# A change to a kernel

A Trainium2 kernel in raw Bass. Each change is traced through the code before it is run; then its result is given, and at the end why.

## The inputs

From the reference program:

~~~python
D_MODEL = 1024
BATCH = 1
SEQ = 512
DEPTH = 1
N_HEADS = 8
HEAD_DIM = 64
V_DIM = 2 * HEAD_DIM
ROPE_THETA = 10000.0
Q_BLOCK = 128
SSM_GROUP = 16
SSM_GROUPS = 32
SSM_WIDTH = SSM_GROUP * SSM_GROUPS
SSM_STATE = 64
DT_MIN = 0.001
DT_MAX = 0.1
D_FF = 2816
CONV_WIDTH = 3
EPS = 1e-6
QK_COLS = N_HEADS * 2 * HEAD_DIM
V_COLS = N_HEADS * V_DIM
GATE_COLS = 2 * D_MODEL
IN_COLS = 2 * QK_COLS + V_COLS + SSM_WIDTH + GATE_COLS
N_ATTN_HEADS = 8
ATTN_WIDTH = N_ATTN_HEADS * HEAD_DIM
DILATED_PATTERNS = ((128, 1), (512, 4), (2048, 16))
SPAN = 128
MAX_DILATION = 16
PAD_MULT = MAX_DILATION * SPAN
LRU_WIDTH = D_MODEL // 2
N_LRU_BLOCKS = 8
LRU_BLOCK = LRU_WIDTH // N_LRU_BLOCKS
CONV_WIDTH_2 = 4
LRU_C = 8.0
MIX_WIDTH = ATTN_WIDTH + LRU_WIDTH
IN_WIDTH = 3 * ATTN_WIDTH + 2 * LRU_WIDTH
D_FF_2 = 4 * D_MODEL
NORM_EPS = 1e-6
_drawn_inputs = setup_inputs
def setup_inputs(seed=0):
    out = dict(first_inputs(seed))
    for name, value in second_inputs(seed + 1).items():
        if name != "x":
            out[name + "_2"] = value
    return out
def setup_inputs(seed=0):
    import zlib
    import numpy as np
    out = dict(_drawn_inputs(seed))
    spreads = {}
    factors = {'q_norm_gain': 4.401,
     'k_norm_gain': 5.575,
     'lambda_q1': 64.0,
     'subln_gain': 3.762,
     'ssm_a_re': 64.0,
     'ssm_a_im': 32.296,
     'ssm_log_dt': 34.336,
     'ssm_b_re': 45.744,
     'ssm_b_im': 46.008,
     'ssm_c_re': 45.88,
     'ssm_c_im': 45.752,
     'b_glu': 49.986,
     'norm2_gain': 3.644,
     'conv_b': 3.052,
     'b_rgate_2': 64.0,
     'b_igate_2': 64.0,
     'mix_norm_pre_2': 7.285,
     'mix_norm_post_2': 8.0,
     'mlp_norm_pre_2': 8.0,
     'mlp_norm_post_2': 8.0,
     'conv_b_2': 8.0}
    for name, (base, spread) in spreads.items():
        noise = np.random.default_rng([zlib.crc32(name.encode()), seed]).standard_normal(out[name].shape)
        drawn = base * np.exp(spread * noise) if base else spread * noise
        out[name] = __import__('jax').numpy.asarray(drawn.astype(out[name].dtype))
    for name, factor in factors.items():
        out[name] = (out[name] * factor).astype(out[name].dtype)
    return out
~~~

## The kernel

This version passes the check below. Parts that the changes do not touch are left out, as marked.

~~~python
from contextlib import ExitStack
import concourse.bass as bass
from concourse import mybir
P = 128
T = 512
D = 1024
KT = D // P
HEADS = 8
QB = T // P
FF1 = 2816 // P
FF2 = 4096 // P
SSM_T = 512 // P
LANE_T = 2048 // P
PAIRS = 4
LRU_T = 512 // P
CHUNK = 8
STEP = 8
NCH = T // STEP
GRP = 16
EPS = 1e-6
LAM_INIT = 0.8 - 0.6
TWO_PI = 6.283185307179586
RING = 4
BIG = 12582912.0
# ... lines 25 to 27 left out
ALU = mybir.AluOpType
ACT = mybir.ActivationFunctionType
AX = mybir.AxisListType
C_ID, C_ONES, C_BLK, C_ROT, C_MULT, C_EPS, C_EPS64, C_HPI = 0, 128, 256, 384, 512, 1024, 1025, 1026
N_CONST = 1028
M_ID, M_TRI, M_UNI = 0, 128, 256
N_MASK = 256 + 512
PARAMS = {}
# ... lines 36 to 42 left out
N_PARAM = _at
def chunks_of(tiles):
    return [(a, min(a + CHUNK, tiles)) for a in range(0, tiles, CHUNK)]
def ffn_order(tiles):
    n = len(chunks_of(tiles))
    out = [("up", 0)]
    for c in range(1, n):
        out += [("up", c), ("down", c - 1)]
    return out + [("down", n - 1)]
# ... lines 52 to 70 left out
UNITS = unit_order()
UNIT = {name: n for n, name in enumerate(UNITS)}
TILE = {}
TILES_AFTER = []
# ... lines 75 to 84 left out
SPLIT = {}
# ... lines 86 to 90 left out
GR_AT = [[], [0], [1], [], [2, 3]]
SRC = {}
# ... lines 93 to 97 left out
(L_DT, L_Z, L_TH, L_N, L_R, L_MAG, L_TANH, L_S, L_C, L_SIN, L_CM1, L_COS, L_NR, L_NI, L_CR, L_CI,
 L_T1, L_T2, L_T3, L_C2, L_S2, L_C4, L_S4, L_M8) = range(24)
PI_1, PI_2, PI_3 = 6.28125, 0.0019350051879882812, 3.0199159795074593e-07
def aux_order():
    x, y, s = [("stat", 1), "lam", "kt"], [], []
    for name in ("bt", ("er", 0), ("er", 1), "e", "y"):
        s += [(name, 0), (name, 1)]
    for h in range(HEADS + 2):
        g = h - 1
        if 0 <= g < HEADS:
            x.append(("vt", g))
            s += [("s", g, 0), ("s", g, 1)]
        if h >= 2:
            y.append(("pv", h - 2))
        if 0 <= g < HEADS:
            s += [("t", g, 0), ("t", g, 1)]
        if h < HEADS:
            x.append(("ssq_k", h))
            y.append(("rot_k", h))
        if h >= 2:
            x.append(("ssq_o", h - 2))
        if 0 <= g < HEADS:
            s += [("s", g, 2), ("s", g, 3)]
        if h < HEADS:
            x.append(("ssq_q", h))
            y.append(("rot_q", h))
        if 0 <= g < HEADS:
            s += [("t", g, 2), ("t", g, 3)]
    x += [("stat", 2), ("stat", 3)]
    for t in range(LRU_T):
        x.append(("rg", t))
        y.append(("ig", t))
    for j in range(PAIRS + 1):
        if j > 0:
            for i in (0, 2):
                s += [("p", j - 1, i), ("p", j - 1, i + 1), ("t2", j - 1, i), ("t2", j - 1, i + 1)]
            y.append(("pv2", j - 1))
        if j < PAIRS:
            x.append(("vt2", j))
    x += [("stat", n) for n in (4, 5, 6)]
    return x, y, s
EXPS = {name: n for n, name in enumerate(u for u in aux_order()[2] if u[0] in ("s", "p"))}
XUSE, YUSE, SUSE = ({name: n for n, name in enumerate(names)} for names in aux_order())
def build(nc, weights, x_dram, consts, rope, masks, params, ssm_b, ssm_c, lru_w, out):
    with ExitStack() as ctx:
        def sb(name, shape, dt=F32, scope=ctx):
            return scope.enter_context(nc.sbuf_tensor(name, shape, dt))
        def sem(name):
            return ctx.enter_context(nc.semaphore(name))
        w_raw = sb("w_raw", [P, RING, KT, P])
        w_hi = sb("w_hi", [P, RING, KT, P], F32R)
        w_lo = sb("w_lo", [P, RING, KT, P], F32R)
# ... lines 150 to 157 left out
        rstd = sb("rstd", [P, T])
        lam_t = sb("lam_t", [P, 8])
        lcf = sb("lcf", [P, 8, LRU_T])
        with ExitStack() as first:
            gates = sb("gates", [P, 16, T], scope=first)
            y5 = sb("y5", [P, SSM_T, T], scope=first)
            with ExitStack() as s:
                gt = sb("gt", [P, 2, LANE_T, STEP + 1, GRP], scope=s)
                toep = sb("toep", [P, 2 * LANE_T, P], scope=s)
                e_sb = sb("e_sb", [P, 2, LANE_T, P], scope=s)
                lane = sb("lane", [P, 24, LANE_T], scope=s)
                pw = sb("pw", [P, 2, STEP + 1, LANE_T], scope=s)
                m16 = sb("m16", [P, GRP], scope=s)
                skip = sb("skip", [P, SSM_T, GRP], scope=s)
            with ExitStack() as s:
                rtab = sb("rtab", [P, 2, T], scope=s)
                kq_raw = sb("kq_raw", [P, 2, T], scope=s)
                kq_rs = sb("kq_rs", [P, 3, T], scope=s)
                rope_a = sb("rope_a", [P, 2, T], scope=s)
                kk = sb("kk", [P, 2, T], scope=s)
                qq = sb("qq", [P, 2, T], scope=s)
                v_raw = sb("v_raw", [P, T], scope=s)
                vv = sb("vv", [P, 2, QB, P], scope=s)
                pr = sb("pr", [P, 2, 2, T], scope=s)
                pa = sb("pa", [P, 2, T], scope=s)
                pt = sb("pt", [P, QB, T], scope=s)
                soft = sb("soft", [P, 2, 8], scope=s)
            mix_hi = sb("mix_hi", [P, KT, T], F32R, scope=first)
            mix_lo = sb("mix_lo", [P, KT, T], F32R, scope=first)
        with ExitStack() as s:
            act_hi = sb("act_hi", [P, 2, CHUNK, T], F32R, scope=s)
            act_lo = sb("act_lo", [P, 2, CHUNK, T], F32R, scope=s)
            cnv = sb("cnv", [P, 2, 2, T], scope=s)
            hsrc = sb("hsrc", [P, 2, T], scope=s)
            cu = sb("cu", [P, 2, T], scope=s)
        acc = sb("acc", [P, KT, T])
        with ExitStack() as s:
            mx2_hi = sb("mx2_hi", [P, KT, T], F32R, scope=s)
            mx2_lo = sb("mx2_lo", [P, KT, T], F32R, scope=s)
# ... lines 197 to 232 left out
        u_dram, y_dram = (nc.dram_tensor(n, (2 * LANE_T, GRP, STEP, NCH), F32).ap() for n in ("u_dram", "y_dram"))
        k_dram = nc.dram_tensor("k_dram", (2 * LANE_T, GRP, P), F32).ap()
        def mix(m):
            return gates[:, 8 + m]
        def psum(name, shape):
            return ctx.enter_context(nc.psum_tensor(name, shape, F32))
        pg = [psum(f"pg{b}", [P, T]) for b in range(2)]
        px, py = psum("px", [P, T]), psum("py", [P, T])
        ps = [psum(f"ps{b}", [P, 2, T]) for b in range(2)]
        w_landed = [sem(f"w_landed{s}") for s in range(RING)]
        hi_done = sem("hi_done")
        lo_in = [sem(f"lo_in{s}") for s in range(RING)]
        tile_done = sem("tile_done")
        pg_free = [sem(f"pg_free{b}") for b in range(2)]
        px_full, px_free = sem("px_full"), sem("px_free")
        py_full, py_free = sem("py_full"), sem("py_free")
        ps_full, ps_free = sem("ps_full"), [sem(f"ps_free{b}") for b in range(2)]
        src_done, xhi_done, xlo_done = sem("src_done"), sem("xhi_done"), sem("xlo_done")
        x_landed = [sem(f"x_landed{n}") for n in range(4)]
        m_landed = sem("m_landed")
        c_landed, p_landed, s_landed, r_landed, l_landed, x2_landed = (
            sem(n) for n in ("c_landed", "p_landed", "s_landed", "r_landed", "l_landed", "x2_landed"))
        stored = sem("stored")
        sq_done, sq_read, rstd_ready = sem("sq_done"), sem("sq_read"), sem("rstd_ready")
        sq5_read, gained = sem("sq5_read"), sem("gained")
        lane_act, lane_dve, lam_dve = sem("lane_act"), sem("lane_dve"), sem("lam_dve")
        e_made, g_made, scanned, states, toep_zero, kt_made = (
            sem(n) for n in ("e_made", "g_made", "scanned", "states", "toep_zero", "kt_made"))
        u_out, u_in, k_out, k_in, y_out, y_in = (sem(n) for n in ("u_out", "u_in", "k_out", "k_in", "y_out", "y_in"))
        gelu_done = sem("gelu_done")
        act_c, dve_c = sem("act_c"), sem("dve_c")
        roped, maxed, combed, o_sq, o_done = (sem(n) for n in ("roped", "maxed", "combed", "o_sq", "o_done"))
        rs_k, rs_q, rs_o = sem("rs_k"), sem("rs_q"), sem("rs_o")
        cnv_act, silu_done, res_done, fin_done = sem("cnv_act"), sem("silu_done"), sem("res_done"), sem("fin_done")
        fin_mul, fin_pool = sem("fin_mul"), sem("fin_pool")
        xc_act, xc_done, la_done, tt_dve, tt_act, lru_h = (sem(n) for n in ("xc_act", "xc_done", "la_done", "tt_dve", "tt_act", "lru_h"))
        pv2_hi, cnv_done, gelu2_done, acc_done = sem("pv2_hi"), sem("cnv_done"), sem("gelu2_done"), sem("acc_done")
        ident = cst[:, C_ID:C_ID + P]
        ones = cst[:, C_ONES:C_ONES + P]
        block_ones = cst[:, C_BLK:C_BLK + P]
        rotate = cst[:, C_ROT:C_ROT + P]
        mult = cst[:, C_MULT:C_MULT + T]
        ident_b = msk[:, M_ID:M_ID + P]
        def par(name, i=0):
            a, w = PARAMS[name]
            return prm[:, a + i:a + i + 1]
        def pars(name):
            a, w = PARAMS[name]
            return prm[:, a:a + w]
        def cc(i):
            return cst[:, i:i + 1]
        def evacuated(eng, name):
            eng.wait_ge(pg_free[TILE[name] % 2], TILE[name] // 2 + 1)
        def px_read(eng, name):
            eng.wait_ge(px_free, XUSE[name] + 1)
        def py_read(eng, name):
            eng.wait_ge(py_free, YUSE[name] + 1)
        def ps_read(eng, name):
            eng.wait_ge(ps_free[SUSE[name] % 2], SUSE[name] // 2 + 1)
        def ps_ready(eng, name):
            eng.wait_ge(ps_full, SUSE[name] + 1)
            return ps[SUSE[name] % 2]
        block = ctx.enter_context(nc.Block())
        @block.sync
        def _(sp):
            for n in range(4):
                sp.dma_start(hid[:, 2 * n:2 * n + 2], x_dram[:, 2 * n:2 * n + 2]).then_inc(x_landed[n], 16)
            def weights_to(u):
                sp.dma_start(w_raw[:, u], weights[u].rearrange("p (k m) -> p k m", k=KT)).then_inc(w_landed[u], 16)
            sp.dma_start(cst[:], consts).then_inc(c_landed, 16)
            weights_to(0)
            sp.dma_start(prm[:], params).then_inc(p_landed, 16)
            weights_to(1)
            sp.dma_start(msk_raw, masks).then_inc(m_landed, 16)
            sp.dma_start(b_in[:], ssm_b).then_inc(s_landed, 16)
            sp.dma_start(c_in[:], ssm_c).then_inc(s_landed, 16)
            weights_to(2)
            weights_to(3)
            def next_weights(u):
                sp.wait_ge(lo_in[u % RING], 16 * (u // RING))
                sp.dma_start(w_raw[:, u % RING], weights[u].rearrange("p (k m) -> p k m", k=KT))\
                    .then_inc(w_landed[u % RING], 16)
            for u in range(RING, 2 * RING):
                next_weights(u)
            for t in range(SSM_T):
                evacuated(sp, ("u", t))
                sp.dma_start(u_dram.rearrange("g i s c -> (g i) (s c)")[P * t:P * t + P], hid[:, t]).then_inc(u_out, 16)
                if t < 3:
                    next_weights(2 * RING + t)
            sp.wait_ge(u_out, 16 * SSM_T)
            for r in range(STEP):
                sp.dma_start(u_rows[GRP * r:GRP * r + GRP], u_dram[:, :, STEP - 1 - r, :].rearrange("g i c -> i g c"))\
                    .then_inc(u_in, 16)
            for u in range(2 * RING + 3, 20):
                next_weights(u)
            sp.wait_ge(kt_made, 1)
            sp.dma_start(k_dram.rearrange("(s j) i m -> (j i) s m", j=STEP), kt).then_inc(k_out, 16)
            sp.wait_ge(toep_zero, 1)
            sp.wait_ge(k_out, 16)
            for r in range(STEP):
                sp.dma_start(toep[GRP * r:GRP * r + GRP, :, GRP * (STEP - 1 - r):P],
                             k_dram[:, :, 0:GRP * (r + 1)].rearrange("g i m -> i g m")).then_inc(k_in, 16)
            for u in (20, 21):
                next_weights(u)
            ps_read(sp, ("y", 0))
            ps_read(sp, ("y", 1))
            for r in range(STEP):
                sp.dma_start(y_dram[:, :, r, :].rearrange("g i c -> i g c"), y_rows[GRP * r:GRP * r + GRP]).then_inc(y_out, 16)
            sp.wait_ge(y_out, 16 * STEP)
            for t in range(SSM_T):
                sp.dma_start(hid[:, t], y_dram.rearrange("g i s c -> (g i) (s c)")[P * t:P * t + P]).then_inc(y_in, 16)
            for u in range(22, 24):
                next_weights(u)
            full = len(UNITS) // RING
            with sp.Fori(24 // RING, full) as r:
                for s in range(RING):
                    sp.wait_ge(lo_in[s], r * 16)
                    sp.dma_start(w_raw[:, s], weights[r * RING + s].rearrange("p (k m) -> p k m", k=KT))\
                        .then_inc(w_landed[s], 16)
            for u in range(full * RING, len(UNITS)):
                next_weights(u)
            for k in range(KT):
                sp.wait_ge(fin_pool if k % 2 else fin_done, k // 2 + 1)
                sp.dma_start(out[:, k], hid[:, k]).then_inc(stored, 16)
            sp.wait_ge(stored, 16 * KT)
        @block.gpsimd
        def _(pool):
            def lo(u, s):
                pool.wait_ge(hi_done, u + 1)
                pool.dma_start(w_lo[:, s], w_raw[:, s], accum_op=ALU.add).then_inc(lo_in[s], 16)
            for v in range(16):
                lo(v, v % RING)
            pool.wait_ge(g_made, 1)
            pool.memset(toep[:], 0.0).then_inc(toep_zero, 1)
            for v in range(16, len(UNITS)):
                lo(v, v % RING)
            for m in range(1, KT, 2):
                pool.wait_ge(fin_mul, m + 1)
                pool.tensor_tensor(hid[:, m], hid[:, m], acc[:, m], ALU.add).then_inc(fin_pool, 1)
        @block.tensor
        def _(pe):
            def tile(u, o, xh, xl, first_split=None, ks=range(KT), off=0, ahead_of=None):
                s, bank = u % RING, pg[o % 2]
                pe.wait_ge(lo_in[s], 16 * (u // RING + 1))
                if o >= 2:
                    pe.wait_ge(pg_free[o % 2], o // 2)
                ks = list(ks)
                for n, k in enumerate(ks):
                    if ahead_of is not None:
                        ahead_of(k)
                    if first_split is not None:
                        pe.wait_ge(xlo_done, first_split + n + 1)
                    wh, wl = w_hi[:, s, off + k, :], w_lo[:, s, off + k, :]
                    pe.matmul(bank[:], wh, xh(k), start=n == 0, stop=False)
                    pe.matmul(bank[:], wh, xl(k), start=False, stop=False)
                    last = pe.matmul(bank[:], wl, xh(k), start=False, stop=n == len(ks) - 1)
                last.then_inc(tile_done, 1)
            def named(name, xh, xl, **kw):
                tile(UNIT[name], TILE[name], xh, xl, **kw)
            def model(t_hi, t_lo):
                return (lambda k: t_hi[:, k]), (lambda k: t_lo[:, k])
            XH, XL = model(x_hi, x_lo)
            def x_use(name):
                if XUSE[name] > 0:
                    pe.wait_ge(px_free, XUSE[name])
            def y_use(name):
                if YUSE[name] > 0:
                    pe.wait_ge(py_free, YUSE[name])
            def s_use(name):
                n = SUSE[name]
                if n >= 2:
                    pe.wait_ge(ps_free[n % 2], n // 2)
                return ps[n % 2]
            def statistic(n):
                x_use(("stat", n))
                pe.wait_ge(sq_read, (KT - 2) * (n if n < 5 else n - 1))
                pe.matmul(px[:], ones, sq_sum[:], start=True, stop=False)
                pe.wait_ge(sq_done, KT * n)
                pe.matmul(px[:], ones, sqr[:, (KT - 1) % 2], start=False, stop=True).then_inc(px_full, 1)
            def stat5(k):
                if k == 0:
                    x_use(("stat", 5))
                pe.wait_ge(sq_done, KT * 4 + k + 1)
                pe.matmul(px[:], ones, sqr[:, k % 2], start=k == 0, stop=k == KT - 1)\
                    .then_inc(px_full if k == KT - 1 else sq5_read, 1)
# ... lines 418 to 420 left out
            pe.wait_ge(lam_dve, 1)
            pe.matmul(px[:, 0:2], ones, lam_t[:, 0:2], start=True, stop=True).then_inc(px_full, 1)
            def input_turns():
                pe.wait_ge(s_landed, 32)
                for r in range(2):
                    bank = s_use(("bt", r))
                    for t in range(SSM_T):
                        last = pe.transpose(bank[:, 0, P * t:P * t + P], b_in[:, t, r, :], ident)
                    last.then_inc(ps_full, 1)
            def flat(bank):
                return bank[:].rearrange("p a t -> p (a t)")
            def into_turns(half):
                for r in range(2):
                    bank = flat(s_use((("er", half), r)))
                    pe.wait_ge(e_made, r + 1)
                    for n in range(LANE_T // 2):
                        last = pe.transpose(bank[:, P * n:P * n + P], e_lane[:, r, LANE_T // 2 * half + n, :], ident)
                    last.then_inc(ps_full, 1)
            def chunk_inputs():
                ps_read(pe, (("er", 1), 0))
                ps_read(pe, (("er", 1), 1))
                pe.wait_ge(u_in, 16 * STEP)
                for r in range(2):
                    bank = flat(s_use(("e", r)))
                    for n in range(LANE_T):
                        for h in range(2):
                            last = pe.matmul(bank[64 * h:64 * h + 64, NCH * n:NCH * n + NCH],
                                             e_sb[:, r, n, 64 * h:64 * h + 64], u_rows[:, 2 * n + h, :], start=True, stop=True)
                    last.then_inc(ps_full, 1)
            def kernels():
                x_use("kt")
                pe.wait_ge(g_made, 1)
                for t in range(SSM_T):
                    for r in range(2):
                        for q in range(4):
                            n = 4 * t + q
                            last = pe.matmul(px[32 * q:32 * q + 32, P * t:P * t + P], b_lane[:, r, 32 * n:32 * n + 32],
                                             gt[:, r, n, 0:STEP, :].rearrange("p d c -> p (d c)"), start=r == 0, stop=r == 1)
                last.then_inc(px_full, 1)
# ... lines 460 to 485 left out
            def scores(h, i):
                bank, w = s_use(("s", h, i)), P * (i + 1)
                pe.wait_ge(roped, 2 * h + 2)
                for c in range(2):
                    r = slice(64 * c, 64 * c + 64)
                    pe.matmul(bank[:, c, 0:w], qq[r, h % 2, P * i:P * i + P], kk[r, h % 2, 0:w], start=True, stop=False)
                for c in range(2):
                    last = pe.matmul(bank[:, c, P * i:w], ident_b, msk[:, M_TRI:M_TRI + P], start=False, stop=True)
                last.then_inc(ps_full, 1)
            def turn(h, i):
                bank = s_use(("t", h, i))
                pe.wait_ge(combed, 4 * h + i + 1)
                for j in range(i + 1):
                    last = pe.transpose(bank[:, 0, P * j:P * j + P], pa[:, i % 2, P * j:P * j + P], ident)
                last.then_inc(ps_full, 1)
            def kq_sums(h, name, n):
                x_use(("ssq_" + name, h))
                evacuated(pe, (name, h))
                pe.matmul(px[:], block_ones, kq_sq[n], start=True, stop=True).then_inc(px_full, 1)
                y_use(("rot_" + name, h))
                pe.matmul(py[:], rotate, kq_raw[:, n], start=True, stop=True).then_inc(py_full, 1)
            def glu(m):
                tile(UNIT[("glu", m // 2)], TILE[("glu", m)], XH, XL, first_split=SPLIT["g"] if m == 0 else None,
                     ks=range(4), off=4 * (m % 2))
            for h in range(HEADS + 2):
                g = h - 1
                attends = 0 <= g < HEADS
                if h < HEADS:
                    named(("k", h), XH, XL)
                if attends:
                    x_use(("vt", g))
                    evacuated(pe, ("v", g))
                    for j in range(QB):
                        last = pe.transpose(px[:, P * j:P * j + P], v_raw[:, P * j:P * j + P], ident)
                    last.then_inc(px_full, 1)
                    scores(g, 0)
                    scores(g, 1)
                if h == HEADS + 1:
                    glu(2)
                if h >= 2:
                    y_use(("pv", h - 2))
                    px_read(pe, ("vt", h - 2))
                    ps_read(pe, ("t", h - 2, 2))
                    ps_read(pe, ("t", h - 2, 3))
                    for j in range(QB):
                        last = pe.matmul(py[:, P * j:T], vv[:, h % 2, j, :], pt[:, j, P * j:T],
                                         start=j == 0, stop=j == QB - 1)
                    last.then_inc(py_full, 1)
                if h < HEADS:
                    named(("q", h), XH, XL)
# ... lines 536 to 542 left out
                if h >= 2:
                    x_use(("ssq_o", h - 2))
                    pe.wait_ge(o_sq, h - 1)
                    pe.matmul(px[:], ones, kq_sq[2], start=True, stop=True).then_inc(px_full, 1)
                if attends:
                    scores(g, 2)
# ... lines 549 to 563 left out
            MH, ML = model(mix_hi, mix_lo)
# ... lines 565 to 583 left out
            def lru_gate(t):
                for c, (bank, use, full, name) in enumerate(((px, x_use, px_full, "rg"), (py, y_use, py_full, "ig"))):
                    use((name, t))
                    if c == 0:
                        pe.wait_ge(xc_done, 3 * t + 3)
                        pe.wait_ge(l_landed, 16)
                    pe.matmul(bank[:], lru_b[:, c, t], xc[:, t], start=True, stop=True).then_inc(full, 1)
            for t in range(LRU_T):
                named(("xr", t), XH, XL, first_split=SPLIT["norm3"] if t == 0 else None)
                if t > 0:
                    lru_gate(t - 1)
            def scores2(j, i):
                bank, w = s_use(("p", j, i)), P * (i + 1)
                for c in range(2):
                    r = slice(64 * c, 64 * c + 64)
                    pe.matmul(bank[:, c, 0:w], qq2[r, j % 2, P * i:P * i + P], kk2[r, j % 2, 0:w], start=True, stop=False)
                for c in range(2):
                    last = pe.matmul(bank[:, c, 0:w], ident_b, msk[:, M_UNI + T - w:M_UNI + T], start=False, stop=True)
                last.then_inc(ps_full, 1)
            def turn2(j, i):
                bank = s_use(("t2", j, i))
                pe.wait_ge(combed, 4 * (HEADS + j) + i + 1)
                for c in range(2):
                    for b in range(i + 1):
                        last = pe.transpose(bank[:, c, P * b:P * b + P], pr2[:, i % 2, c, P * b:P * b + P], ident)
                last.then_inc(ps_full, 1)
            def values2(j, i):
                if i == 0:
                    y_use(("pv2", j))
                ps_read(pe, ("t2", j, i))
                for b in range(i + 1):
                    for c in range(2):
                        r = slice(64 * c, 64 * c + 64)
                        last = pe.matmul(py[r, P * i:P * i + P], vv2[:, b, r], pt2[:, i % 2, c, b, :],
                                         start=b == 0, stop=b == i)
                if i == QB - 1:
                    last.then_inc(py_full, 1)
            for j in range(PAIRS + 1):
                g = j - 1
# ... lines 623 to 662 left out
            def last_pair(k):
                if k >= 4:
                    pe.wait_ge(xlo_done, SPLIT["rec"] + k - 3)
                if k == 3:
                    py_read(pe, ("pv2", PAIRS - 1))
# ... lines 668 to 672 left out
        def _(act):
            sent = {}
            def put(ins, s):
                ins.then_inc(s, 1)
                sent[s.name] = sent.get(s.name, 0) + 1
                return sent[s.name]
            def hi(u):
                if u >= len(UNITS):
                    return
                s = u % RING
                act.wait_ge(w_landed[s], 16 * (u // RING + 1))
                if u >= RING:
                    act.wait_ge(tile_done, TILES_AFTER[u - RING])
                act.activation(w_hi[:, s], w_raw[:, s], ACT.Copy)
                put(act.activation(w_lo[:, s], w_raw[:, s], ACT.Copy, scale=-1.0), hi_done)
            def ahead(name):
                hi(UNIT[name] + RING - 1)
            def done(name):
                act.wait_ge(tile_done, TILE[name] + 1)
                return pg[TILE[name] % 2][:]
            def free(ins, name):
                ins.then_inc(pg_free[TILE[name] % 2], 1)
            def px_ready(name):
                act.wait_ge(px_full, XUSE[name] + 1)
            def py_ready(name):
                act.wait_ge(py_full, YUSE[name] + 1)
            def split_hi(group, k, dst, src):
                act.wait_ge(src_done, SRC[group] + k + 1)
                put(act.activation(dst, src, ACT.Copy), xhi_done)
            def square(n, k, src):
                if k >= 2 and n == 5:
                    act.wait_ge(sq5_read, k - 1)
                elif k >= 2:
                    act.wait_ge(sq_read, (KT - 2) * (n - 1 if n < 5 else n - 2) + max(1, k - 2))
                elif n > 1:
                    act.wait_ge(px_full, XUSE[("stat", n - 1)] + 1)
                put(act.activation(sqr[:, k % 2], src, ACT.Square), sq_done)
            def ln_and_exp():
                act.preload_act_table_set("natural_log_exp_and_others")
            def inverse_root(n, dst, power=-0.5):
                if n > 1:
                    ln_and_exp()
                px_ready(("stat", n))
                act.activation(dst[:], px[:], ACT.Ln, bias=cc(C_EPS), scale=1.0 / D).then_inc(px_free, 1)
                px_read(act, ("stat", n))
                put(act.activation(dst[:], dst[:], ACT.Exp, scale=power), rstd_ready)
# ... lines 719 to 752 left out
            def gate(g):
                ahead(("gate", g))
                free(act.activation(gates[:, g], done(("gate", g)), ACT.Sigmoid), ("gate", g))
            for g in range(16):
# ... lines 757 to 768 left out
                if g == 13:
                    for h in range(2):
                        bank = ps_ready(act, ("y", h))[:].rearrange("p a t -> p (a t)")
                        act.activation(y_rows.rearrange("p (n h) c -> p h n c", h=2)[:, h],
                                       bank.rearrange("p (n c) -> p n c", c=NCH), ACT.Copy)\
                            .then_inc(ps_free[SUSE[("y", h)] % 2], 1)
            act.dma_start(rtab[:], rope).then_inc(r_landed, 16)
            act.wait_ge(y_in, 16 * SSM_T)
            for t in range(SSM_T):
                put(act.activation(y5[:, t].rearrange("p (c s) -> p s c", s=STEP), hid[:, t].rearrange("p (s c) -> p s c", c=NCH),
                                   ACT.Gelu_apprx_tanh), gelu_done)
            def exps(use, dst, w, i, negmax, sums):
                act.wait_ge(maxed, EXPS[use] + 1)
                bank = ps_ready(act, use)
                for c in range(2):
                    kw = {"accum_out": sums[:, i % 2, 2 + c:3 + c]} if sums is not None else {}
                    ins = act.activation(dst[:, c, 0:w], bank[:, c, 0:w], ACT.Exp, bias=negmax[:, i % 2, c:c + 1], **kw)
                    ins.then_inc(ps_free[SUSE[use] % 2] if c else act_c, 1)
            def exps1(h, i):
                if 4 * h + i >= 2:
                    act.wait_ge(combed, 4 * h + i - 1)
                exps(("s", h, i), pr[:, i % 2], P * (i + 1), i, soft, soft)
            def turned(h, i):
                w = P * (i + 1)
                bank = ps_ready(act, ("t", h, i))
                act.activation(pt[:, 0:i + 1, P * i:w], bank[:, 0, 0:w].rearrange("p (j q) -> p j q", q=P), ACT.Copy)\
                    .then_inc(ps_free[SUSE[("t", h, i)] % 2], 1)
            def kq_out(h, name, n, gain):
                ahead((name, h))
                a = done((name, h))
                if h > 0:
                    act.wait_ge(roped, 2 * h - 1 + n)
                act.activation(kq_sq[n], a, ACT.Square)
                free(act.activation(kq_raw[:, n], a, ACT.Copy, scale=par(gain)), (name, h))
            def head_root(use, n, eps, scale, ready):
                px_ready(use)
                act.activation(kq_rs[:, n], px[:], ACT.Ln, bias=cc(eps), scale=scale).then_inc(px_free, 1)
                px_read(act, use)
                put(act.activation(kq_rs[:, n], kq_rs[:, n], ACT.Exp, scale=-0.5), ready)
            def glu(m):
                if m % 2 == 0:
                    ahead(("glu", m // 2))
                a = done(("glu", m))
                if m >= 2:
                    act.wait_ge(src_done, SRC["s"] + m - 1)
                free(act.activation(sqr[:, m % 2], a, ACT.Sigmoid, bias=par("b_glu", m)), ("glu", m))
            ln_and_exp()
            for h in range(HEADS + 2):
# ... lines 817 to 832 left out
                if h >= 2:
                    py_ready(("pv", h - 2))
                    put(act.activation(kq_sq[2], py[:], ACT.Square), o_sq)
                    act.activation(hid[:, h - 2], py[:], ACT.Copy).then_inc(py_free, 1)
                if h < HEADS:
                    kq_out(h, "q", 1, "qg")
# ... lines 839 to 912 left out
            def lru_gate(t):
                px_ready(("rg", t))
                act.activation(ra[:, t], px[:], ACT.Sigmoid, bias=par("b_r", t)).then_inc(px_free, 1)
                py_ready(("ig", t))
                act.activation(ii[:, t], py[:], ACT.Sigmoid, bias=par("b_i", t)).then_inc(py_free, 1)
            for t in range(LRU_T):
                ahead(("xr", t))
# ... lines 920 to 924 left out
            def turned2(j, i):
                w = P * (i + 1)
                bank = ps_ready(act, ("t2", j, i))
                act.activation(pt2[:, i % 2, :, 0:i + 1, :], bank[:, :, 0:w].rearrange("p c (b q) -> p c b q", q=P), ACT.Copy)\
                    .then_inc(ps_free[SUSE[("t2", j, i)] % 2], 1)
            def exps2(j, i):
                n = 4 * j + i
                if n >= 2:
                    ps_ready(act, ("t2", (n - 2) // 4, (n - 2) % 4))
                exps(("p", j, i), pr2[:, i % 2], P * (i + 1), i, soft2, None)
# ... lines 935 to 1012 left out
        def _(dve):
            sent = {}
            def put(ins, s):
                ins.then_inc(s, 1)
                sent[s.name] = sent.get(s.name, 0) + 1
                dve.wait_ge(s, sent[s.name])
            def link(ins):
                put(ins, dve_c)
            def done(name):
                dve.wait_ge(tile_done, TILE[name] + 1)
                return pg[TILE[name] % 2][:]
            def free(ins, name):
                ins.then_inc(pg_free[TILE[name] % 2], 1)
                evacuated(dve, name)
            def tt_(out_, a, b, op=ALU.mult):
                return dve.tensor_tensor(out_, a, b, op)
            def stt(out_, a, s, b, op0=ALU.mult, op1=ALU.mult):
                return dve.scalar_tensor_tensor(out_, a, s, b, op0, op1)
            def ts(out_, a, s1, op0, s2=None, op1=ALU.bypass):
                return dve.tensor_scalar(out_, a, s1, s2, op0, op1)
            def split_lo(n, dst, src, hi_):
                dve.wait_ge(xhi_done, n + 1)
                put(tt_(dst, src, hi_.bitcast(F32), ALU.subtract), xlo_done)
            def root_ready(n):
                dve.wait_ge(rstd_ready, n)
            def add_squares(n, k):
                if 1 <= k < KT - 1:
                    dve.wait_ge(sq_done, KT * (n - 1) + k + 1)
                    put(tt_(sq_sum[:], sqr[:, 0] if k == 1 else sq_sum[:], sqr[:, k % 2], ALU.add), sq_read)
            def scaled(group, m, gain, last=KT - 1):
                put(ts(nrm[:, m % 2], hid[:, m], par(gain, m), ALU.mult), src_done)
                for k in ([m - 1] if m > 0 else []) + ([m] if m == last else []):
                    split_lo(SPLIT[group] + k, x_lo[:, k], nrm[:, k % 2], x_hi[:, k])
# ... lines 1046 to 1059 left out
            def L(i):
                return lane[:, i]
# ... lines 1062 to 1095 left out
            dve.wait_ge(s_landed, 32)
            def times(dst, t0, a, b, c, d, op):
                tt_(dst, a, b)
                link(tt_(t0, c, d))
                return tt_(dst, dst, t0, op)
            def square_of(c, n, qc, qn):
                tt_(L(qc), L(c), L(c))
                tt_(L(L_T3), L(n), L(n))
                link(tt_(L(qn), L(c), L(n)))
                tt_(L(qc), L(qc), L(L_T3), ALU.subtract)
                link(ts(L(qn), L(qn), 2.0, ALU.mult))
# ... lines 1107 to 1112 left out
                def top(i):
                    return pw[:, i, n:n + 1, :].broadcast_to([P, n, LANE_T])
# ... lines 1115 to 1123 left out
            def powers(i, d):
                return pw[:, i, 0:d].rearrange("p d (n o) -> p n d o", o=1).broadcast_to([P, LANE_T, d, GRP])
            def spread(a, d):
                return a.rearrange("p n (o c) -> p n o c", o=1).broadcast_to([P, LANE_T, d, GRP])
            def narrow(wide):
                return wide.rearrange("p r (n h c) -> p r n h c", h=2, c=GRP)
# ... lines 1130 to 1144 left out
            def scalar(i):
                return lane[:, i, :].rearrange("p (n o) -> p n o", o=1).broadcast_to([P, LANE_T, GRP])
# ... lines 1147 to 1164 left out
                def at_n(i):
                    return lane[:, i, :].rearrange("p (t o) -> p t o", o=1).broadcast_to([P, LANE_T, n])
# ... lines 1167 to 1184 left out
            def lanes(bank):
                return bank[:].rearrange("p a t -> p (a t)").rearrange("p (n c) -> p n c", c=NCH)
# ... lines 1187 to 1234 left out
            link(stt(lcf[:, 5], lcf[:, 4], 2.0, lcf[:, 5], ALU.mult, ALU.add))
            link(ts(lcf[:, 6], lcf[:, 5], 8.0, ALU.mult))
            link(ts(lcf[:, 7], lcf[:, 5], -8.0, ALU.mult))
            def maximum(use, w, i, s):
                bank = ps_ready(dve, use)
                put(dve.tensor_reduce(s[:, i % 2, 0:2], bank[:, :, 0:w], AX.X, ALU.max, negate=True), maxed)
            def combine(h, i):
                w, s = P * (i + 1), soft[:, i % 2]
                ps_read(dve, ("s", h, i))
                link(dve.reciprocal(s[:, 4:6], s[:, 2:4]))
                link(ts(s[:, 5:6], s[:, 5:6], lam_t[:, 5:6], ALU.mult))
                link(ts(pr[:, i % 2, 1, 0:w], pr[:, i % 2, 1, 0:w], s[:, 5:6], ALU.mult))
                n = 4 * h + i
                if n >= 2:
                    ps_ready(dve, ("t", (n - 2) // 4, (n - 2) % 4))
                put(stt(pa[:, i % 2, 0:w], pr[:, i % 2, 0, 0:w], s[:, 4:5], pr[:, i % 2, 1, 0:w], ALU.mult, ALU.add), combed)
            def turned(h, i):
                w = P * (i + 1)
                bank = ps_ready(dve, ("t", h, i))
                dve.tensor_copy(pt[:, 0:i + 1, P * i:w], bank[:, 0, 0:w].rearrange("p (j q) -> p j q", q=P))\
                    .then_inc(ps_free[SUSE[("t", h, i)] % 2], 1)
                ps_read(dve, ("t", h, i))
            def rope_step(h, name, n, ready, dst):
                evacuated(dve, (name, h))
                tt_(rope_a[:, 0], kq_raw[:, n], rtab[:, 0])
                dve.wait_ge(py_full, YUSE[("rot_" + name, h)] + 1)
                tt_(rope_a[:, 1], py[:], rtab[:, 1]).then_inc(py_free, 1)
                py_read(dve, ("rot_" + name, h))
                link(tt_(rope_a[:, 0], rope_a[:, 0], rope_a[:, 1], ALU.add))
                dve.wait_ge(ready, h + 1)
                put(tt_(dst[:, h % 2], rope_a[:, 0], kq_rs[:, n]), roped)
            dve.wait_ge(r_landed, 16)
            for h in range(HEADS + 2):
                g = h - 1
                attends = 0 <= g < HEADS
                if attends:
                    maximum(("s", g, 0), P, 0, soft)
                    maximum(("s", g, 1), 2 * P, 1, soft)
                    combine(g, 0)
                    combine(g, 1)
                if h == HEADS:
                    for t in range(SSM_T):
                        split_lo(SPLIT["g"] + t, x_lo[:, t], y5[:, t], x_hi[:, t])
                if h == HEADS + 1:
                    for m in range(SSM_T):
                        evacuated(dve, ("glu", m))
                        put(tt_(y5[:, m], y5[:, m], sqr[:, m % 2]), src_done)
                    for m in range(SSM_T):
                        split_lo(SPLIT["s"] + m, x_lo[:, 4 + m], y5[:, m], x_hi[:, 4 + m])
                if attends:
                    turned(g, 1)
                if h >= 2:
                    py_read(dve, ("pv", h - 2))
                    dve.wait_ge(rs_o, h - 1)
                    put(stt(hid[:, h - 2], hid[:, h - 2], lam_t[:, 6:7], kq_rs[:, 2]), o_done)
                if attends:
                    maximum(("s", g, 2), 3 * P, 2, soft)
# ... lines 1292 to 1318 left out
            def taps(i, n):
                col, t = (i, FF1 + i)[n], cnv[:, i % 2, n]
                dve.wait_ge(cnv_act, 2 * i + n + 1)
                link(stt(t[:, 1:T], cu[:, n, 0:T - 1], par("cw", 44 + col), t[:, 1:T], ALU.mult, ALU.add))
                put(stt(t[:, 2:T], cu[:, n, 0:T - 2], par("cw", col), t[:, 2:T], ALU.mult, ALU.add), cnv_done)
            def product(i):
                dve.wait_ge(silu_done, i + 1)
                put(tt_(hsrc[:, i % 2], cnv[:, i % 2, 0], cnv[:, i % 2, 1]), src_done)
# ... lines 1327 to 1360 left out
            def lru_factor(t):
                dve.wait_ge(la_done, t + 1)
                link(tt_(nrm[:, t % 2], ra[:, t], ra[:, t]))
                put(stt(tt[:, t], nrm[:, t % 2], 1.0, tt[:, t], ALU.add, ALU.mult), tt_dve)
                py_read(dve, ("ig", t))
                link(tt_(ii[:, t], ii[:, t], xc[:, t]))
            def recurrence(t):
                dve.wait_ge(tt_act, t + 1)
                link(tt_(ii[:, t], ii[:, t], tt[:, t]))
                put(dve.tensor_tensor_scan(xc[:, t], ra[:, t], ii[:, t], 0.0, ALU.mult, ALU.add), lru_h)
# ... lines 1371 to 1381 left out
            def combine2(j, i):
                w, s = P * (i + 1), soft2[:, i % 2]
                ps_read(dve, ("p", j, i))
                for c in range(2):
                    link(dve.tensor_tensor_reduce(pr2[:, i % 2, c, 0:w], pr2[:, i % 2, c, 0:w], mult[:, T - w:T], 1.0, 0.0,
                                                  ALU.mult, ALU.add, s[:, 2 + c:3 + c]))
                link(dve.reciprocal(s[:, 4:6], s[:, 2:4]))
                ts(pr2[:, i % 2, 0, 0:w], pr2[:, i % 2, 0, 0:w], s[:, 4:5], ALU.mult)
                put(ts(pr2[:, i % 2, 1, 0:w], pr2[:, i % 2, 1, 0:w], s[:, 5:6], ALU.mult), combed)
            def turned2(j, i):
                w = P * (i + 1)
                bank = ps_ready(dve, ("t2", j, i))
                dve.tensor_copy(pt2[:, i % 2, :, 0:i + 1, :], bank[:, :, 0:w].rearrange("p c (b q) -> p c b q", q=P))\
                    .then_inc(ps_free[SUSE[("t2", j, i)] % 2], 1)
                ps_read(dve, ("t2", j, i))
            def gr_out(t):
                free(tt_(sqr[:, t % 2], done(("gr", t)), rstd[:]), ("gr", t))
            for j in range(1, PAIRS + 1):
# ... lines 1400 to 1429 left out
                if g >= 0:
                    dve.wait_ge(pv2_hi, g + 1)
                    tt_(mx2_lo[:, g], py[:], mx2_hi[:, g].bitcast(F32), ALU.subtract).then_inc(py_free, 1)
                    py_read(dve, ("pv2", g))
            for m in range(KT):
# ... lines 1435 to 1466 left out
    def tiles(w, m):
        return w[:, m * P:(m + 1) * P].reshape(-1, P, P).transpose(1, 0, 2)
# ... lines 1469 to 1489 left out
def _constants():
# ... lines 1491 to 1511 left out
    rope = np.stack([np.tile(np.cos(ang.astype(np.float64)), (4, 1)), np.tile(np.sin(ang.astype(np.float64)), (4, 1))], axis=1)
    return c, m, rope.astype(np.float32)
def _parameters(i):
    import numpy as np
    def cols(a):
        return np.asarray(a).reshape(-1, P).T
    def lanes(a):
        return np.asarray(a).reshape(LANE_T, P).T
# ... lines 1520 to 1522 left out
    parts = {
# ... lines 1524 to 1526 left out
        "qg": cols(np.tile(i["q_norm_gain"][0], 2)), "kg": cols(np.tile(i["k_norm_gain"][0], 2)),
# ... lines 1528 to 1551 left out
def kernel(**inputs):
# ... lines 1553 to 1563 left out
    args = [nc.dram_tensor(n, a.shape, mybir.dt.from_np(a.dtype), kind="ExternalInput").ap() for n, a in arrays.items()]
    args.append(nc.dram_tensor("out", (P, KT, T), F32, kind="ExternalOutput").ap())
# ... lines 1566 to 1569 left out
~~~

## The check

Each version is built for the chip and then run in the instruction-level simulator with its race detector on. The run must end, and the outputs must be finite and agree with the reference within bounds. A version can fail by a data race, a semaphore race, a deadlock, NaN or inf, wrong values, a read of memory that it has not written, or a refusal by the build. The simulator fills memory that was never written with NaN and refuses most reads of bytes that still belong to an earlier tile.

## Change 1, to the kernel above

~~~diff
--- before.py
+++ after.py
@@ -113,14 +113,12 @@
             s += [("t", g, 0), ("t", g, 1)]
         if h < HEADS:
             x.append(("ssq_k", h))
-            y.append(("rot_k", h))
         if h >= 2:
             x.append(("ssq_o", h - 2))
         if 0 <= g < HEADS:
             s += [("s", g, 2), ("s", g, 3)]
         if h < HEADS:
             x.append(("ssq_q", h))
-            y.append(("rot_q", h))
         if 0 <= g < HEADS:
             s += [("t", g, 2), ("t", g, 3)]
     x += [("stat", 2), ("stat", 3)]
@@ -173,7 +171,8 @@
                 rtab = sb("rtab", [P, 2, T], scope=s)
                 kq_raw = sb("kq_raw", [P, 2, T], scope=s)
                 kq_rs = sb("kq_rs", [P, 3, T], scope=s)
-                rope_a = sb("rope_a", [P, 2, T], scope=s)
+                rope_a = sb("rope_a", [P, T], scope=s)
+                kq_rot = sb("kq_rot", [P, 2, T], scope=s)
                 kk = sb("kk", [P, 2, T], scope=s)
                 qq = sb("qq", [P, 2, T], scope=s)
                 v_raw = sb("v_raw", [P, T], scope=s)
@@ -260,6 +259,7 @@
             sem(n) for n in ("e_made", "g_made", "scanned", "states", "toep_zero", "kt_made"))
         u_out, u_in, k_out, k_in, y_out, y_in = (sem(n) for n in ("u_out", "u_in", "k_out", "k_in", "y_out", "y_in"))
         gelu_done = sem("gelu_done")
+        swapped = [sem("swapped_k"), sem("swapped_q")]
         act_c, dve_c = sem("act_c"), sem("dve_c")
         roped, maxed, combed, o_sq, o_done = (sem(n) for n in ("roped", "maxed", "combed", "o_sq", "o_done"))
         rs_k, rs_q, rs_o = sem("rs_k"), sem("rs_q"), sem("rs_o")
@@ -343,14 +343,33 @@
                 sp.dma_start(hid[:, t], y_dram.rearrange("g i s c -> (g i) (s c)")[P * t:P * t + P]).then_inc(y_in, 16)
             for u in range(22, 24):
                 next_weights(u)
-            full = len(UNITS) // RING
-            with sp.Fori(24 // RING, full) as r:
-                for s in range(RING):
-                    sp.wait_ge(lo_in[s], r * 16)
-                    sp.dma_start(w_raw[:, s], weights[r * RING + s].rearrange("p (k m) -> p k m", k=KT))\
-                        .then_inc(w_landed[s], 16)
-            for u in range(full * RING, len(UNITS)):
-                next_weights(u)
+            def weights_range(first, end):
+                inner, outer = -(-first // RING), end // RING
+                for u in range(first, inner * RING):
+                    next_weights(u)
+                with sp.Fori(inner, outer) as r:
+                    for s in range(RING):
+                        sp.wait_ge(lo_in[s], r * 16)
+                        sp.dma_start(w_raw[:, s], weights[r * RING + s].rearrange("p (k m) -> p k m", k=KT))\
+                            .then_inc(w_landed[s], 16)
+                for u in range(outer * RING, end):
+                    next_weights(u)
+            def swap_halves(h, name, n):
+                evacuated(sp, (name, h))
+                if h > 0:
+                    sp.wait_ge(roped, 2 * h + n - 1)
+                for b in range(0, P, 64):
+                    sp.dma_start(kq_rot[b:b + 32, n], kq_raw[b + 32:b + 64, n]).then_inc(swapped[n], 16)
+                    sp.dma_start(kq_rot[b + 32:b + 64, n], kq_raw[b:b + 32, n]).then_inc(swapped[n], 16)
+            ahead = 2 * RING - 2
+            weights_range(16, UNIT[("k", 0)] + ahead)
+            for h in range(HEADS):
+                next_weights(UNIT[("k", h)] + ahead)
+                swap_halves(h, "k", 0)
+                next_weights(UNIT[("q", h)] + ahead)
+                swap_halves(h, "q", 1)
+                next_weights(UNIT[("v", h)] + ahead)
+            weights_range(UNIT[("v", HEADS - 1)] + ahead + 1, len(UNITS))
             for k in range(KT):
                 sp.wait_ge(fin_pool if k % 2 else fin_done, k // 2 + 1)
                 sp.dma_start(out[:, k], hid[:, k]).then_inc(stored, 16)
@@ -502,8 +521,6 @@
                 x_use(("ssq_" + name, h))
                 evacuated(pe, (name, h))
                 pe.matmul(px[:], block_ones, kq_sq[n], start=True, stop=True).then_inc(px_full, 1)
-                y_use(("rot_" + name, h))
-                pe.matmul(py[:], rotate, kq_raw[:, n], start=True, stop=True).then_inc(py_full, 1)
             def glu(m):
                 tile(UNIT[("glu", m // 2)], TILE[("glu", m)], XH, XL, first_split=SPLIT["g"] if m == 0 else None,
                      ks=range(4), off=4 * (m % 2))
@@ -1256,14 +1273,15 @@
                 ps_read(dve, ("t", h, i))
             def rope_step(h, name, n, ready, dst):
                 evacuated(dve, (name, h))
-                tt_(rope_a[:, 0], kq_raw[:, n], rtab[:, 0])
-                dve.wait_ge(py_full, YUSE[("rot_" + name, h)] + 1)
-                tt_(rope_a[:, 1], py[:], rtab[:, 1]).then_inc(py_free, 1)
-                py_read(dve, ("rot_" + name, h))
-                link(tt_(rope_a[:, 0], rope_a[:, 0], rope_a[:, 1], ALU.add))
+                tt_(rope_a[:], kq_raw[:, n], rtab[:, 0])
+                dve.wait_ge(swapped[n], 64 * (h + 1))
+                link(tt_(kq_rot[:, n], kq_rot[:, n], rtab[:, 1]))
+                link(tt_(rope_a[:], rope_a[:], kq_rot[:, n], ALU.add))
                 dve.wait_ge(ready, h + 1)
-                put(tt_(dst[:, h % 2], rope_a[:, 0], kq_rs[:, n]), roped)
+                put(tt_(dst[:, h % 2], rope_a[:], kq_rs[:, n]), roped)
             dve.wait_ge(r_landed, 16)
+            ts(rtab[0:32, 1], rtab[0:32, 1], -1.0, ALU.mult)
+            link(ts(rtab[64:96, 1], rtab[64:96, 1], -1.0, ALU.mult))
             for h in range(HEADS + 2):
                 g = h - 1
                 attends = 0 <= g < HEADS
~~~

### Trace

1. Hunks in order.
 - `aux_order`: drops `("rot_k", h)` and `("rot_q", h)` from the py list, renumbering YUSE.
 - SBUF: `rope_a` becomes [P, T]; `kq_rot` [P, 2, T] is new.
 - Semaphores: `swapped` is a list of two.
 - SP: the tail loop from unit 24 becomes `weights_range(16, UNIT[("k", 0)] + ahead)`, then eight heads of `next_weights` with `swap_halves`, then another `weights_range`. It touches `w_raw`, `w_landed`, `lo_in`, `kq_raw`, `kq_rot`.
 - PE: `kq_sums` loses the rotation matmul into py.
 - DVE: `rope_step` reads `kq_rot`; two `ts` negate rows 0:32 and 64:96 of the sine table.

2. The py list. Per head it now holds only `("pv", h-2)` from the attention part, then `ig` and `pv2`. Removed with the entries: PE's `y_use` and increment of py_full, and DVE's wait on py_full, increment of py_free and `py_read`. Both sides of each use leave together, so `("pv", 0)` has YUSE 0 and `y_use` skips its wait; ACT waits for py_full 1 and releases to 1. `("pv", 1)` waits for py_free 1. `("ig", 0)` becomes 8. The counts agree.

3. `kq_rot` values. With b = 0, rows 0:32 receive kq_raw rows 32:64 and rows 32:64 receive rows 0:32; b = 64 does the same for the upper half. The product needs a minus on rows 0:32 and 64:96, which the two new `ts` put into `rtab[:, 1]`. The sine is tiled four times over 32 rows, so each row keeps its angle. `rotate` itself is built in `_constants`, partly left out, so the sign convention cannot be confirmed from it. The operands start at partitions 0 and 64, each in place in one quadrant. The first `ts` has no wait of its own, but `link` on the second waits for a later instruction of a strict FIFO engine, and the two touch disjoint rows. `r_landed` precedes both.

4. Is `kq_rot` reused safely? Four DMAs of 16 give 64 per head on `swapped[n]`. DVE waits for 64*(h+1): 64 for head 0, 256 for head 3, 512 for head 7. Each is the full sum of everything issued, so no partial count can pass. The Trainium skill's warning about two DMAs sharing a semaphore ("DMA: Bandwidth & Descriptors") concerns an intermediate count. SP starts head h only after `roped` 2h+n-1: for h = 1, n = 0 that is 1, the k step of head 0; for n = 1 it is 2, the q step. DVE reaches that put after its reads of `kq_rot[:, n]`. This closes.

5. Is `kq_raw` overwritten under the swap? ACT waits for `roped` 2h-1+n before its copy. `roped` comes after DVE's wait on `swapped[n]`, which comes after the DMA reads landed. The read side has `evacuated(sp, (name, h))`, raised by ACT's copy into `kq_raw`. Closed by that `free`.

6. Weights on SP, counted from the top. Units 0 to 3 go by `weights_to`. Then `range(RING, 2 * RING)` sends 4 to 7; `2 * RING + t` for t < 3 sends 8, 9, 10; `range(2 * RING + 3, 20)` sends 11 to 19; `(20, 21)`, then `range(22, 24)` sends 22 and 23. All of these lines remain. The removed loop began at `24 // RING` = 6, so unit 24 was next. The new call begins at 16. Are units 16 to 23 sent again?

7. `weights_range(16, end)`: inner = -(-16 // 4) = 4, outer = end // 4. UNIT[("k", 0)] depends on `unit_order`, which is left out; the four u units and sixteen gates would put it at 20, so end = 26 and outer = 6. The first `for` is empty. Fori trip r = 4 does `sp.wait_ge(lo_in[s], 64)` and DMAs `weights[16 + s]` into `w_raw[:, s]`. Nothing in the block makes this the first sending of unit 16: `range(2 * RING + 3, 20)` already sent it.

8. What does slot 0 hold then? Unit 20. It was sent by `next_weights(20)`, waiting for lo_in[0] >= 80, the completion of lo(16). The repeat waits for only 64, the completion of lo(12), already satisfied. The readers of unit 20 are ACT's `hi(20)`, two activations, and Pool's accumulating DMA `lo(20)`. SP's other waits before the repeat are `ps_read` of y, y_out, and lo_in[2], lo_in[3] >= 80, that is lo(18) and lo(19). The y wait may cover ACT's hi(20), but none covers the read by `lo(20)`: its increment takes lo_in[0] to 96, and SP waits for no such value before the write. The write of `w_raw[:, 0]` and that read are unordered.

9. Slots 2 and 3 are plainer. `next_weights(22)` issues a DMA into `w_raw[:, 2]`, `next_weights(23)` one into slot 3, then the Fori issues units 18 and 19 into the same two slots with waits already met. No wait on w_landed or on lo(22) lies between. The Trainium skill says that DMAs through one engine or queue are not ordered in completion ("DMA: Bandwidth & Descriptors"), so two writes of one buffer are unordered, and ACT's hi(22) reads the same bytes with no order to the second.

10. Semaphores suffer too. ACT's wait for unit 22 is w_landed[2] >= 96; increments of the repeated unit 18 can fill that count together with those of unit 22. From trip r = 5 the counts in each slot run 32 ahead, so hi(24) with w_landed[0] >= 112 is met by a repeated old unit. Weights would be stale and the results wrong if the run got that far.

11. Could the repeat hang instead? Trip r = 4 needs lo_in 64 and trip r = 5 needs 80, both supplied by units already converted, so SP proceeds and issues. Extra landings only make waits pass sooner. No hang precedes the overlap.

12. The later head loop: `next_weights(UNIT[("k", h)] + 6)` waits for lo of UNIT + 2, whose hi is issued by an earlier `ahead`, so it needs nothing behind the swap. If k, q, v are consecutive, offsets +6, +7, +8, +9 are continuous. That order is in `unit_order`, left out.

13. Weighing. The rotation part holds up. The repeated sending of units 16 to 23 does not depend on an unseen line, and the overwrite of `w_raw` is unordered on every schedule with the pending readers and with the DMAs of units 22 and 23. It is met before the wrong weights reach an output. A semaphore race on w_landed is the near alternative, since the same DMAs share it; slot 0, the first repeated write, meets a memory conflict with `lo(20)` first. The forecast is a data race on `w_raw`.

Verdict before the run: it fails with a data race (chance of passing: 4 in 100).

### Result

The version failed with a data race.

~~~text
RaceCondition: Single-core race (core 0)
WRITE(w_raw) without proper synchronization with prior op READ(w_raw) that updates lo_in0 to 96, but this WRITE only waited on lo_in0 >= 80. Both are SDMA packets (numbered per (queue, engine) ring, over the whole run, in the order their producers registered them): prior is packets on SWDGE queue 0 (qPoolDynamic) engines 0,1,2,3,4,5,6,7,8,9,10,11,12,13,14,15 (#20 on engine 0); current is packets on HWDGE queue of SP (qSPDynamicHW) engines 0,1,2,3,4,5,6,7,8,9,10,11,12,13,14,15 (#66 on engine 0): different DMA queues, and nothing but a waited semaphore orders packets across queues. Remedy: wait  [cut]
Prior Instruction I-447 :  PL DMACopy wait:S[hi_done]>=21 out=[dt.float32r@w_lo_set:[[4096, 128], [1, 1024]]] in=[dt.float32@w_raw_set:[[4096, 128], [1, 1024]]] queue=qPoolDynamic mode=Copy oob_is_err=True cce_op=AluOpType.add single_packet=False ant_dge_precooked=False  update:S[lo_in0]+=16
Current Instruction I-163 :  SP DMACopy out=[dt.float32@w_raw_set:[[4096, 128], [1, 1024]], R64[SP_bcreg0_lo:SP_bcreg0_hi]] in=[dt.float32@weights_set:R[SP_tmp_161][[1024, 128], [1, 1024]], R64[SP_bcreg0_lo:SP_bcreg0_hi]] queue=qSPDynamicHW mode=Copy oob_is_err=True cce_op=AluOpType.bypass single_packet=False ant_dge_precooked=True  update:S[w_landed0]+=16
~~~

## Trying a fix

Steps 6 to 8 found it: unit 16, resent from 16, writes slot 0 after waiting on `lo_in0` >= 80, while `lo(20)` (`hi_done` >= 21) still reads it and raises `lo_in0` to 96. The message is cut at its remedy. Sending must resume at 24, unrolled.

~~~diff
--- before.py
+++ after.py
@@ -363,5 +363,6 @@
                     sp.dma_start(kq_rot[b + 32:b + 64, n], kq_raw[b:b + 32, n]).then_inc(swapped[n], 16)
             ahead = 2 * RING - 2
-            weights_range(16, UNIT[("k", 0)] + ahead)
+            for u in range(24, UNIT[("k", 0)] + ahead):
+                next_weights(u)
             for h in range(HEADS):
                 next_weights(UNIT[("k", h)] + ahead)
~~~

Each unit is now sent once, and unit 24 waits for `lo_in0` >= 96, the very count in the message. `UNIT[("k", 0)]` is likely 20, which leaves units 24 and 25 here; the plain loop avoids a `Fori` with no trips. The remaining risks are the left-out unit order, the sign taken over from `rotate`, and a hidden race around `kq_rot`. The printed waits order its reuse, so passing is likely. Chance of passing: 84 in 100.

The patched version passed the check.

The run confirms that resuming at unit 24 removes the reported race, and that the rotation by DMA passes in the simulator; the patched version was not run on a chip. The patch cures the fault and gives up nothing of the change. "Sending must resume at 24, unrolled" holds for the 24; if `UNIT[("k", 0)]` is 20, unrolling avoids a `Fori` with no trips there. The unit order stayed a guess at left-out lines.

## Why change 1 failed

The rule that decides the case is stated in the message: packets on different DMA queues are ordered only by a waited semaphore, so the write of SP's queue must come after a wait that covers the completion of Pool's read. The Trainium skill ("DMA: Bandwidth & Descriptors") agrees that only the full completion count shows that a DMA is done. Before the change, the loop began at `24 // RING` = 6, so each unit was sent once, and from unit 4 on each sending waited for `lo` of the unit four earlier.

A chip could give wrong results (not run): unit 20's weights can be overwritten with unit 16's, and surplus increments on `w_landed` can release later units early.

The trace in hindsight. The forecast of the trace was right. Steps 6 to 8 decided it and hold, except that step 8's list of SP's other waits leaves out `lo_in[1]` >= 80 in `next_weights(21)`. That wait covers lo(17) and does not order the read by `lo(20)`. Step 7's UNIT[("k", 0)] = 20 and step 12's unit order rest on the left-out `unit_order`; step 13's claim not to depend on an unseen line is a little strong, since the `Fori` trip needs that index large enough, which the failing write confirms. The double writes of step 9 and the `w_landed` surplus of step 10 follow from the printed lines but were not reported; the patched version has neither, as nothing is resent. Step 3's open sign question is settled in the simulator by the pass.

To carry over. When a change replaces a loop that continues an unrolled sequence of ring-buffer loads, list every index already issued above it and check that the new start is the next one, then compare its first wait with the count raised by the slot's current reader.
